# A change to a kernel

A Trainium2 kernel in Tile for eight cores. Each change is traced through the code before it is run; then its result is given, and at the end why.

## The inputs

From the reference program:

~~~python
D_MODEL = 1024
BATCH = 1
SEQ = 256
DEPTH = 1
HEAD_DIM = 64
FOX_HEADS = 8
NSA_HEADS = 8
NSA_KV_HEADS = 2
CMP_BLOCK = 32
CMP_STRIDE = 16
CMP_HIDDEN = 256
SLC_BLOCK = 64
SLC_TOPK = 16
WINDOW = 512
Q_BLOCK = 128
N_GROUPS = 4
EXPERTS_PER_GROUP = 4
N_EXPERTS = N_GROUPS * EXPERTS_PER_GROUP
TOP_K_IN_GROUP = 2
D_EXPERT = 512
RMS_EPS = 1e-6
NEG_INF = -1e30
FORCE_SCORE = 1e4
FOX_W = FOX_HEADS * HEAD_DIM
NSA_W = NSA_HEADS * HEAD_DIM
NSA_KV_W = NSA_KV_HEADS * HEAD_DIM
IN_COLS = (FOX_W, FOX_W, FOX_W, FOX_HEADS,
           NSA_W, NSA_KV_W, NSA_KV_W, NSA_KV_W, NSA_KV_W, NSA_KV_W, NSA_KV_W, 3 * NSA_HEADS,
           D_MODEL, D_MODEL)
D_IN = sum(IN_COLS)
kernel_name = "hybrid_fox_nsa_hiermoe_block"
~~~

## The kernel

This version passes the check below.

~~~python
import numpy as np
import ml_dtypes
from concourse import mybir
import concourse.bass as bass
C8 = ("core_a", "core_b", "hbm")
BF = mybir.dt.bfloat16
F16 = mybir.dt.float16
F32 = mybir.dt.float32
F32R = mybir.dt.float32r
I32 = mybir.dt.int32
ALU = mybir.AluOpType
ACTF = mybir.ActivationFunctionType
AX = mybir.AxisListType
CAP = 64
GELU_C = 0.7978845608028654
def input_shard_spec():
    return {
        "w_fox_up": (None, None, C8),
        "w_nsa_up": (None, None, C8),
        "w_out": (None, None, C8),
        "cmp_k_w1": (None, "core_b", None),
        "cmp_v_w1": (None, "core_b", None),
        "cmp_k_pos": (None, "core_b", None),
        "cmp_v_pos": (None, "core_b", None),
        "norm_ffn_g": (None, C8),
        "w_group": (None, C8, None),
        "w_router": (None, C8, None),
        "b_forget": (None, C8),
    }
def make_consts():
    i = np.arange(128)
    iota = np.broadcast_to(np.arange(64.0), (128, 64))
    end = np.arange(16) * 16 + 31
    cm = [np.where(end[None, :] > (i[:, None] + 128 * t), -1e30, 0.0) for t in range(2)]
    valid = (i[:, None] >= 31).astype(float)
    c = np.concatenate([iota, cm[0], cm[1], valid, valid * 0], axis=1)
    slopes = 2.0 ** -(np.arange(8) + 1.0)
    al = slopes[:, None] * np.concatenate([np.arange(256), end])[None, :]
    return c.astype(ml_dtypes.bfloat16), al.astype(ml_dtypes.bfloat16)
def kernel(tc, ins, outs):
    nc = tc.nc
    with tc.tile_pool(name="sb", bufs=1) as sb, \
            tc.tile_pool(name="rot", bufs=2) as rot, \
            tc.tile_pool(name="psp", bufs=8, space=bass.MemoryType.PSUM) as psp, \
            tc.manual_schedule(engines={mybir.EngineType.PE, mybir.EngineType.DVE, mybir.EngineType.Activation, mybir.EngineType.Pool, mybir.EngineType.SP}):
        body(tc, nc, ins, outs[0], sb, rot, psp)
def body(tc, nc, ins, out, sb, rot, psp):
    V, A, G, T, SY = nc.vector, nc.scalar, nc.gpsimd, nc.tensor, nc.sync
    cb_np, al_np = make_consts()
    cb_dram = nc.inline_tensor(cb_np)
    al_dram = nc.inline_tensor(al_np.astype(np.float32))
    def S(shape, dt, name):
        return sb.tile(shape, dt, name=name)
    def P(shape, dt, name):
        return psp.tile(shape, dt, name=name, tag="ps")
    hall = S([128, 8, 64], F32, "hall")
    kall = [S([65, 8, 128], F32, f"kall{t}") for t in range(2)]
    vall = S([128, 8, 128], F16, "vall")
    oall = [S([128, 8, 128], F16, f"oall{t}") for t in range(2)]
    mall = [S([128, 8, 128], F16, f"mall{t}") for t in range(2)]
    xall2 = S([128, 2, 8, 128], F16, "xall")
    xall = [xall2[:, t] for t in range(2)]
    sall = S([128, 8, 2], F32, "sall")
    yall = [S([128, 8, 64], BF, f"yall{h}") for h in range(2)]
    wr = S([128, 8, 20], BF, "wr")
    rall = [S([128, 8, 128], BF, f"rall{t}") for t in range(2)]
    with tc.collective(replica_groups=[list(range(8))],
                       shared_outs=[wr[:], hall[:], kall[0][0:64], kall[1][0:64], vall[:], oall[0][:], oall[1][:], mall[0][:], mall[1][:], xall2[:], sall[:], yall[0][:], yall[1][:], rall[0][:], rall[1][:]],
                       sems=16) as cc:
        nsem = [0]
        def gather(dst, src, pattern="R p f -> S p R f", how="repeat"):
            s = cc.sems[nsem[0]]
            nsem[0] += 1
            inc = cc.remote_dma_broadcast_einops(dst, src, remote_sem=s, **{how: pattern})
            return s, inc, dst
        def arrive(h):
            cc.wait_inc(h[0], h[1], acquire=[h[2]])
        def after(a, b, sync=True):
            tc.add_manual_dep(a.ins, b.ins.name, mybir.DependencyInfo(mybir.DependencyClass.Sync if sync else mybir.DependencyClass.NoSync, mybir.DependencyReason.DATA), reason="order")
        xt = [S([128, 1024], BF, f"x{t}") for t in range(2)]
        stg0 = S([8, 128], BF, "stg0")
        SY.dma_start(out=xt[0][:], in_=ins["x"][0, 0:128, :])
        A.dma_start(out=stg0[:], in_=ins["norm_mix_g"][0].rearrange("(a p) -> a p", p=128))
        A.dma_start(out=xt[1][:], in_=ins["x"][0, 128:256, :])
        ones = S([128, 128], BF, "ones")
        V.memset(ones[:], 1.0)
        wb = S([128, 512], BF, "wb")
        V.memset(wb[:], 0.0)
        ident = S([128, 128], BF, "ident")
        G.affine_select(ident[:], ones[:], pattern=[[-1, 128]], compare_op=ALU.is_equal, fill=0.0, base=0, channel_multiplier=1)
        ident = ident[:]
        upper = S([128, 128], BF, "upper")
        G.affine_select(upper[:], ones[:], pattern=[[1, 128]], compare_op=ALU.is_ge, fill=0.0, base=0, channel_multiplier=-1)
        upper = upper[:]
        cstrict = S([128, 128], BF, "cstrict")
        G.affine_select(cstrict[:], ones[:], pattern=[[1, 128]], compare_op=ALU.is_ge, fill=0.0, base=-1, channel_multiplier=-1)
        cstrict = cstrict[:]
        mask = S([128, 128], BF, "mask")
        G.affine_select(mask[:], wb[:, 0:128], pattern=[[-1, 128]], compare_op=ALU.is_ge, fill=-1e30, base=0, channel_multiplier=1)
        mask = mask[:]
        mhalf = S([128, 4], F32, "mhalf")
        V.memset(mhalf[:], -0.5)
        dum = S([1, 2], F32, "dum")
        V.memset(dum[:], 0.0)
        stg = S([13, 128], BF, "stg")
        V.memset(stg[:], 0.0)
        keep = S([128, 1], F32, "keep")
        V.memset(keep[:], 1.0)
        onef = S([128, 128], F32, "onef")
        V.memset(onef[:], 1.0)
        qf = S([65, 256], F32, "qf")
        kf = S([65, 256], F32, "kf")
        qn = S([65, 256], F32, "qn")
        kcn = S([65, 16], F32, "kcn")
        hpart = S([128, 64], F32, "hpart")
        V.memset(qf[64:65, :], 1.0)
        V.memset(qn[64:65, :], 1.0)
        V.memset(hpart[:], 0.0)
        A.activation(dum[:], dum[:], ACTF.Softplus)
        idf = S([128, 128], F32, "idf")
        V.tensor_copy(idf[:], ident)
        idh = S([128, 128], F16, "idh")
        V.tensor_copy(idh[:], ident)
        pid = nc.partition_id()
        grp = pid // 4
        sub = pid % 4
        W = ins["w_in"][0].rearrange("(a p) f -> p a f", p=128)
        def rsq(dst, src):
            G.tensor_tensor(dst, src, mhalf[0:src.shape[0], 0:src.shape[1]], op=ALU.pow)
        half = pid % 2
        wA = S([128, 8, 192], BF, "wA")
        wB = S([128, 8, 196], BF, "wB")
        queue = []
        def load(dst, src, depth=3):
            d = SY.dma_start(out=dst, in_=src)
            if depth and len(queue) >= depth:
                after(d, queue[-depth])
            queue.append(d)
            return d
        def win(dst, off, n, depth=0):
            load(dst, W[:, :, bass.ds(off, n)], depth)
        win(wA[:, :, 0:64], pid * 64, 64)
        win(wA[:, :, 64:128], pid * 64 + 512, 64)
        win(wB[:, :, 68:132], 2312 + 128 * sub + 64 * grp, 64)
        win(wB[:, :, 132:164], 2056 + 64 * grp + 32 * half, 32)
        win(wB[:, :, 164:196], 2184 + 64 * grp + 32 * half, 32)
        win(wB[:, :, 0:64], pid * 64 + 1544, 64)
        win(wB[:, :, 64:65], pid + 1536, 1)
        win(wB[:, :, 65:68], pid * 3 + 2824, 3)
        w1 = S([128, 2, 4, 256], BF, "w1")
        for i, n in enumerate(("cmp_k_w1", "cmp_v_w1")):
            src = ins[n][0].rearrange("(j q d) h -> q d j h", j=4, q=4)[:, bass.ds(half * 32, 32)]
            for q in range(4):
                load(w1[32 * q:32 * q + 32, i], src[q], 0)
            if i == 0:
                win(wA[:, :, 128:192], pid * 64 + 1024, 64)
                wg2 = S([128, 8, 2, 128], BF, "wg2")
                win(wg2[:, :, 0, :], pid * 128 + 2848, 128)
        w2 = S([128, 2, 2, 64], BF, "w2")
        load(w2[:, 0], ins["cmp_k_w2"][0].rearrange("(j p) h -> p j h", p=128), 0)
        load(w2[:, 1], ins["cmp_v_w2"][0].rearrange("(j p) h -> p j h", p=128), 0)
        win(wg2[:, :, 1, :], pid * 128 + 3872, 128)
        cb = S([128, cb_np.shape[1]], BF, "cb")
        SY.dma_start(out=cb[:], in_=cb_dram[:, :])
        bfor = S([128, 1], BF, "bfor")
        G.dma_start(out=bfor[:], in_=ins["b_forget"][0].partition_broadcast(128))
        for i, n in enumerate(("cmp_k_pos", "cmp_v_pos")):
            G.dma_start(out=stg[4 * i:4 * i + 4, :].rearrange("j (q d) -> j q d", q=4), in_=ins[n][0].rearrange("(j q) d -> j q d", q=4)[:, :, bass.ds(half * 32, 32)])
        for r, n in ((8, "fox_q_g"), (9, "fox_k_g"), (10, "nsa_q_g"), (11, "nsa_k_g")):
            G.dma_start(out=stg[r:r + 1, 0:64], in_=ins[n][0:1, :])
        G.dma_start(out=stg[12:13, :], in_=ins["norm_ffn_g"][0:1, :])
        for t in range(2):
            G.dma_start(out=kall[t][64:65], in_=al_dram[bass.ds(pid, 1), 128 * t:128 * t + 128].unsqueeze(1).to_broadcast([1, 8, 128]))
        G.dma_start(out=kcn[64:65, :], in_=al_dram[bass.ds(pid, 1), 256:272])
        vld = S([128, 1], F32, "vld")
        bff = S([128, 1], F32, "bff")
        G.tensor_copy(bff[:], bfor[:])
        wup = S([128, 8, 128], BF, "wup")
        wge = S([128, 2, 8, 512], BF, "wge")
        wue = S([128, 2, 8, 512], BF, "wue")
        wde = S([128, 2, 4, 1024], BF, "wde")
        chunks = []
        for e in range(2):
            for h in range(2):
                for w, n in ((wge, "w_gate"), (wue, "w_up")):
                    for q in range(2):
                        o = slice(4 * h + 2 * q, 4 * h + 2 * q + 2)
                        chunks.append((w[:, e, o], ins[n][0, bass.ds(pid * 2 + e, 1)].rearrange("e (k p) f -> p (e k) f", p=128)[:, o]))
        for f in range(4):
            for e in range(2):
                    o = slice(f, f + 1)
                    chunks.append((wde[:, e, o], ins["w_down"][0, bass.ds(pid * 2 + e, 1)].rearrange("e (k p) f -> p (e k) f", p=128)[:, o]))
        def chunk(i, gate=None, part=None):
            w, src = chunks[i]
            if part is not None:
                w, src = w[:, part:part + 1], src[:, part:part + 1]
            d = load(w, src, 4)
            if gate is not None:
                after(d, gate)
        for i in range(2):
            chunk(i)
        ccm = [cb[:, 64:80], cb[:, 80:96]]
        TT = [slice(0, 128), slice(128, 256)]
        def warm(n):
            pw = P([128, 512], F32, "pw")
            for _ in range(n):
                T.matmul(pw[:], lhsT=wb[:, 0:128], rhs=wb[:], start=True, stop=True)
        tgrp = T.partition_id() // 4
        warm(3)
        ss = S([128, 3], F32, "ss")
        sqb = S([128, 2, 1024], BF, "sqb")
        V.scalar_tensor_tensor(sqb[:, 0], xt[0][:], 1.0, xt[0][:], op0=ALU.mult, op1=ALU.mult, accum_out=ss[:, 0:1])
        A.activation(sqb[:, 1, 0:512], xt[1][:, 0:512], ACTF.Square, accum_out=ss[:, 1:2])
        pst = P([128, 8], BF, "pst")
        px = [P([128, 2, 256], BF, f"px{i}") for i in range(4)]
        T.transpose(pst[:], stg0[:], ident[0:8, 0:8])
        for t in range(2):
            for k in range(8):
                T.transpose(px[k // 2][:, k % 2, TT[t]], xt[t][:, 128 * k:128 * k + 128], ident)
        warm(1)
        gm = S([128, 8], F32, "gm")
        V.tensor_copy(gm[:], pst[:])
        hh = [S([128, 256], F16, f"hh{k}") for k in range(8)]
        hl = [S([128, 256], F16, f"hl{k}") for k in range(8)]
        V.scalar_tensor_tensor(sqb[:, 1, 512:1024], xt[1][:, 512:1024], 1.0, xt[1][:, 512:1024], op0=ALU.mult, op1=ALU.mult, accum_out=ss[:, 2:3])
        mse = S([128, 2], F32, "mse")
        rs = S([128, 2], F32, "rs")
        epx = S([128, 2], F32, "epx")
        korder = (0, 2, 4, 6, 1, 3, 5, 7)
        def low(k):
            V.scalar_tensor_tensor(hl[k][:], px[k // 2][:, k % 2], gm[:, k:k + 1], hh[k][:], op0=ALU.mult, op1=ALU.subtract)
        for i in range(9):
            if i < 8:
                k = korder[i]
                A.activation(hh[k][:], px[k // 2][:, k % 2], ACTF.Copy, scale=gm[:, k:k + 1])
            if i:
                low(korder[i - 1])
        V.tensor_tensor(ss[:, 1:2], ss[:, 1:2], ss[:, 2:3], op=ALU.add)
        V.tensor_scalar(mse[:], ss[:, 0:2], 1.0 / 1024, 1e-6, op0=ALU.mult, op1=ALU.add)
        rsq(rs[:], mse[:])
        V.tensor_scalar(epx[:], mse[:], 1e-6, None, op0=ALU.mult)
        def proj(ps, w, c0, c1, split, apart=False):
            order = [(k, t) for k in range(8) for t in range(2)] if apart else [(k, t) for t in range(2) for k in range(8)]
            for k, t in order:
                o = ps[t][:, 0:c1 - c0]
                T.matmul(o, lhsT=hh[k][:, TT[t]], rhs=w[:, k, c0:c1], start=(k == 0), stop=(k == 7 and not split))
                if split:
                    T.matmul(o, lhsT=hl[k][:, TT[t]], rhs=w[:, k, c0:c1], start=False, stop=(k == 7))
        def tiles(ps, n):
            if isinstance(ps, list):
                return [(slice(t, t + 1), ps[t][:, 0:64 * n].rearrange("p (t a b) -> p t a b", t=1, a=n)) for t in range(2)]
            return [(slice(0, 2), ps[:, :, 0:64 * n].rearrange("p t (a b) -> p t a b", a=n))]
        def scaled(ps, n, ms, name):
            z = S([128, 2, n, 64], F32, name)
            for tt, v in tiles(ps, n):
                V.tensor_tensor(z[:, tt], v, ms[:, tt].unsqueeze(3).to_broadcast([128, tt.stop - tt.start, n, 64]), op=ALU.mult)
            return z
        def turned(z, n, name):
            tr = [P([64, 256], F32, f"{name}{i}") for i in range(n)]
            for i in range(n):
                for t in range(2):
                    T.transpose(tr[i][:, TT[t]], z[:, t, i, :], idf[:])
            return [x[:] for x in tr]
        v16 = S([128, 2, 3, 64], F16, "v16")
        fy = S([128, 2], F32, "fy")
        gts = S([128, 2, 3], F32, "gts")
        pA = [P([128, 128], F32, f"pA{t}") for t in range(2)]
        pAv = P([128, 2, 64], F32, "pAv")
        pKV = [P([128, 128], F32, f"pKV{t}") for t in range(2)]
        def step(ps, w, c0, c1, i):
            k = korder[i]
            for h in (hh, hl):
                for t in range(2):
                    T.matmul(ps[t][:, 0:c1 - c0], lhsT=h[k][:, TT[t]], rhs=w[:, k, c0:c1], start=(i == 0 and h is hh), stop=(i == 7 and h is hl))
        for i in range(4):
            step(pA, wA, 0, 128, i)
        for i in range(4):
            step(pA, wA, 0, 128, i + 4)
            step(pKV, wB, 68, 196, i)
        for i in range(4, 8):
            step(pKV, wB, 68, 196, i)
        sA = S([128, 2, 2, 64], F32, "sA")
        for t in range(2):
            A.activation(sA[:, t:t + 1], pA[t][:, 0:128].rearrange("p (t a b) -> p t a b", t=1, a=2), ACTF.Square)
        def scores(q, k, t, name, m=None):
            n = 15 if m is not None else 128 * (t + 1)
            ps_ = P([128, 256], F32, name)
            if isinstance(k, int):
                for i in range(t + 1):
                    T.matmul(ps_[:, TT[i]].unsqueeze(1), lhsT=q[:, TT[t]], rhs=kall[i][:, bass.ds(tgrp * 4 + k, 1), :], start=True, stop=(i < t))
            else:
                T.matmul(ps_[:, 0:n], lhsT=q[:, TT[t]], rhs=k[:, 0:n], start=True, stop=False)
            if m is None:
                T.matmul(ps_[:, n - 128:n], lhsT=ident, rhs=mask, start=False, stop=True)
            else:
                T.matmul(ps_[:, 0:n], lhsT=ident, rhs=m[:, 0:n], start=False, stop=True)
            return ps_, n
        def soft(sc, gate):
            ps_, n = sc
            mx = rot.tile([128, 1], F32, name="mx", tag="mx", bufs=8)
            V.reduce_max(mx[:], ps_[:, 0:n], axis=AX.X, negate=True)
            sm = rot.tile([128, 1], F32, name="sm", tag="sm", bufs=8)
            pe = rot.tile([128, 256], F16, name="pe", tag="pe", bufs=8)
            A.activation(pe[:, 0:n], ps_[:, 0:n], ACTF.Exp, bias=mx[:], accum_out=sm[:])
            return pe, sm, n, gate
        def diag(p):
            pe, sm, n, gate = p
            V.reciprocal(sm[:], sm[:])
            dg = rot.tile([128, 128], F16, name="dg", tag="dg", bufs=8)
            if gate is None:
                G.tensor_scalar(dg[:], idh[:], sm[:], None, op0=ALU.mult)
            else:
                V.tensor_scalar(dg[:], idh[:], sm[:], gate, op0=ALU.mult, op1=ALU.mult)
            return pe, dg, n
        def probs_t(p, name):
            pe, dg, n = p
            pt = P([128, 2, 128], F32, name)
            pts = rot.tile([128, 2, 128], F16, name="pts", tag="pts", bufs=8)
            if n < 128:
                T.matmul(pt[0:n, 0, :], lhsT=pe[:, 0:n], rhs=dg[:], start=True, stop=True)
                V.tensor_copy(pts[0:n, 0, :], pt[0:n, 0, :])
            else:
                for kt in range(n // 128):
                    T.matmul(pt[:, kt, :], lhsT=pe[:, 128 * kt:128 * kt + 128], rhs=dg[:], start=True, stop=True)
                A.activation(pts[:, 0:n // 128], pt[:, 0:n // 128], ACTF.Copy)
            return pts
        def pv(t, i, pts, lo, first, last):
            for kt in range(t + 1):
                T.matmul(po[t][lo:lo + 64, :], lhsT=v16[:, kt, i, :], rhs=pts[:, kt, :], start=(first and kt == 0), stop=(last and kt == t))
        sg = [S([128, 256], F32, f"sg{s}") for s in range(2)]
        def zgate(s):
            pg_ = P([128, 256], F32, f"zg{s}")
            for k in range(8):
                T.matmul(pg_[:], lhsT=wg2[:, k, s, :], rhs=hh[k][:], start=(k == 0), stop=(k == 7))
            return pg_
        def zsig(s, pg_):
            V.tensor_tensor(sg[s][:], pg_[:], rsB[:], op=ALU.mult)
            A.activation(sg[s][:], sg[s][:], ACTF.Tanh, scale=0.5)
        pst2 = P([128, 16], BF, "pst2")
        T.transpose(pst2[:, 0:13], stg[:], ident[0:13, 0:13])
        pQ = P([128, 2, 68], F32, "pQ")
        proj([pQ[:, t] for t in range(2)], wB, 0, 68, True)
        msA = S([128, 2, 2], F32, "msA")
        for t in range(2):
            V.reduce_sum(msA[:, t:t + 1], sA[:, t:t + 1], axis=AX.X)
        V.scalar_tensor_tensor(msA[:], msA[:], 1.0 / 64, epx[:].unsqueeze(2).to_broadcast([128, 2, 2]), op0=ALU.mult, op1=ALU.add)
        G.tensor_tensor(msA[:], msA[:], mhalf[:, 0:1].unsqueeze(1).to_broadcast([128, 2, 2]), op=ALU.pow)
        def sumsq(ps, name):
            m = S([128, 2, 1], F32, name)
            q = S([128, 2, 64], F32, name + "q")
            for t in range(2):
                A.activation(q[:, t], ps[t], ACTF.Square, accum_out=m[:, t])
            return m
        def norm(m):
            V.scalar_tensor_tensor(m[:, :, 0], m[:, :, 0], 1.0 / 64, epx[:], op0=ALU.mult, op1=ALU.add)
            rsq(m[:, :, 0], m[:, :, 0])
        msX = sumsq([p[:, 0:64] for p in pKV], "msX")
        zc = S([128, 2, 2, 4, 32], F32, "zc")
        for t in range(2):
            V.tensor_scalar(zc[:, t], pKV[t][:, 64:128].rearrange("p (a d) -> p a d", a=2).unsqueeze(2).to_broadcast([128, 2, 4, 32]), rs[:, t:t + 1], None, op0=ALU.mult)
        gcol = S([128, 13], F32, "gcol")
        V.tensor_copy(gcol[:], pst2[:, 0:13])
        V.tensor_scalar(gcol[0:64, 8:11:2], gcol[0:64, 8:11:2], 0.125, None, op0=ALU.mult)
        posT = gcol[:, 0:8]
        gffn = gcol[:, 12:13]
        ptc = P([128, 2, 256], F32, "ptc")
        for t in range(2):
            for i in range(2):
                T.transpose(ptc[:, i, TT[t]], zc[:, t, i].rearrange("p q d -> p (q d)"), idf[:])
        norm(msX)
        zA = scaled(pA, 2, msA, "zA")
        fT = turned(zA, 2, "trA")
        msQ = sumsq([pQ[:, t, 0:64] for t in range(2)], "msQ")
        for t in range(2):
            V.scalar_tensor_tensor(fy[:, t:t + 1], pQ[:, t, 64:65], rs[:, t:t + 1], bff[:], op0=ALU.mult, op1=ALU.add)
        for t in range(2):
            V.tensor_scalar(gts[:, t, :], pQ[:, t, 65:68], rs[:, t:t + 1], 0.5, op0=ALU.mult, op1=ALU.mult)
        nlf = S([128, 2], F32, "nlf")
        A.activation(nlf[:], fy[:], ACTF.Softplus, scale=-1.0)
        A.activation(gts[:], gts[:], ACTF.Tanh)
        zX = scaled(pKV, 1, msX, "zX")
        xT = turned(zX, 1, "trX")
        norm(msQ)
        nls = S([128, 2, 2], F16, "nls")
        V.tensor_copy(nls[:, 0], nlf[:])
        V.tensor_tensor(nls[:, 1], nlf[:], nls[:, 0], op=ALU.subtract)
        ck = S([128, 2, 15, 4], F32, "ck")
        ch = S([128, 2, 15, 4], F16, "ch")
        cl = S([128, 15, 4], F16, "cl")
        later = (pid // 2) % 2
        pcv = ptc[:].rearrange("p v (n j q) -> p v n j q", j=4, q=4)
        for q in range(4):
            o = slice(32 * q, 32 * q + 32)
            V.tensor_tensor(ck[o], pcv[o, :, bass.ds(later, 15), :, q], posT[o].rearrange("p (a b) -> p a b", a=2).unsqueeze(2).to_broadcast([32, 2, 15, 4]), op=ALU.add)
        kts = [S([64, 128], F32, f"kts{t}") for t in range(2)]
        kg = []
        def send_k(t):
            if t == 0:
                kc_ = V.tensor_scalar(kts[t][:], xT[0][:, TT[t]], gcol[0:64, 11:12], None, op0=ALU.mult)
            else:
                kc_ = A.activation(kts[t][:], xT[0][:, TT[t]], ACTF.Copy, scale=gcol[0:64, 11:12])
            kg.append(gather(kall[t][0:64], kts[t][:]))
            return kc_
        after(load(wup[0:64], ins["w_fox_up"][0].rearrange("(r p) f -> p r f", p=64), 0), send_k(0))
        V.tensor_copy(ch[:], ck[:])
        V.tensor_tensor(cl[:], ck[:, 0], ch[:, 0], op=ALU.subtract)
        A.activation(kf[0:64, :], fT[1], ACTF.Copy, scale=gcol[0:64, 9:10])
        pc = P([1, 256], F32, "pc")
        for i in range(2):
            T.matmul(pc[:, 0:128], lhsT=nls[:, i, 0:1], rhs=upper, start=(i == 0), stop=(i == 1))
        for i in range(2):
            T.matmul(pc[:, 128:256], lhsT=nls[:, i, 0:1], rhs=ones[:], start=(i == 0), stop=False)
            T.matmul(pc[:, 128:256], lhsT=nls[:, i, 1:2], rhs=upper, start=False, stop=(i == 1))
        A.activation(kf[64:65, :], pc[:], ACTF.Copy)
        V.tensor_scalar(qf[0:64, :], fT[0], gcol[0:64, 8:9], None, op0=ALU.mult)
        proj([pAv[:, t] for t in range(2)], wA, 128, 192, False)
        pch = P([128, 2, 2, 16], F32, "pch")
        for kv_ in range(2):
            for c in range(2):
                ps_ = (ch[:, 0], cl[:]) if kv_ == 0 else (ch[:, 1],)
                for j in range(4):
                    for i, h in enumerate(ps_):
                        T.matmul(pch[:, kv_, c, 0:15], lhsT=w1[:, kv_, j, 128 * c:128 * c + 128], rhs=h[:, :, j], start=(j == 0 and i == 0), stop=(j == 3 and i == len(ps_) - 1))
        A.activation(hpart[:].rearrange("p (a b c) -> p a b c", a=2, b=2)[:, :, :, 0:15], pch[:, :, :, 0:15], ACTF.Copy)
        hg = gather(hall[:], hpart[:])
        send_k(1)
        zQ = scaled(pQ, 1, msQ, "zQ")
        qT = turned(zQ, 1, "trQ")
        V.tensor_scalar(qn[0:64, :], qT[0], gcol[0:64, 10:11], None, op0=ALU.mult)
        dR = S([128, 2, 128], F32, "dR")
        for t in range(2):
            V.tensor_scalar(dR[:, t], idf[:], rs[:, t:t + 1], None, op0=ALU.mult)
        vsend = S([128, 2, 64], F16, "vsend")
        for t in range(2):
            vc_ = A.activation(vsend[:, t], pKV[t][:, 0:64], ACTF.Copy, scale=rs[:, t:t + 1])
        vg = gather(vall[:], vsend[:].rearrange("p a b -> p (a b)"))
        G.tensor_copy(vld[:], cb[:, 96:97])
        brt = S([128, 20], BF, "brt")
        load(brt[:, 0:4], ins["b_group"][0].partition_broadcast(128), 0)
        load(brt[:, 4:20], ins["b_router"][0].partition_broadcast(128), 0)
        wrs = S([128, 20], BF, "wrs")
        load(wrs[:, 0:4], ins["w_group"][0], 0)
        load(wrs[:, 4:20], ins["w_router"][0], 0)
        after(load(wup[64:128], ins["w_nsa_up"][0].rearrange("(r p) f -> p r f", p=64), 0), vc_)
        wo = S([128, 8, 128], BF, "wo")
        wod = load(wo[:], ins["w_out"][0].rearrange("(r p) f -> p r f", p=128), 0)
        after(wod, vc_)
        for i in range(2, 8):
            chunk(i)
        chunk(8, None, 0)
        sf = [scores(qf, kf, t, f"sf{t}") for t in range(2)]
        for t in range(2):
            A.activation(v16[:, t, 0, :], pAv[:, t, :], ACTF.Copy, scale=rs[:, t:t + 1])
        V.tensor_scalar(gts[:], gts[:], 0.5, 0.5, op0=ALU.mult, op1=ALU.add)
        V.tensor_tensor(gts[:, 0, 0:1], gts[:, 0, 0:1], vld[:], op=ALU.mult)
        ef = [soft(sf[t], None) for t in range(2)]
        arrive(kg[0])
        s10 = scores(qn, 0, 0, "ss0")
        s20 = scores(qn, 2, 0, "sw0")
        prb = P([128, 256], F32, "prb")
        for t in range(2):
            T.matmul(prb[:, TT[t]], lhsT=onef[:], rhs=dR[:, t], start=True, stop=True)
        arrive(hg)
        g0 = zgate(0)
        rsB = S([128, 256], F32, "rsB")
        g1 = P([128, 256], F32, "zg1")
        def zpart(a, b):
            for k in range(a, b):
                T.matmul(g1[:], lhsT=wg2[:, k, 1, :], rhs=hh[k][:], start=(k == 0), stop=(k == 7))
        hs = S([128, 64], F32, "hs")
        V.tensor_reduce(hs[:], hall[:, bass.ds(grp * 4, 4), :].rearrange("p r f -> p f r"), axis=AX.X, op=ALU.add)
        h2_ = S([128, 64], F32, "h2_")
        V.scalar_tensor_tensor(h2_[:], hs[:], 0.044715, hs[:], op0=ALU.mult, op1=ALU.mult)
        V.scalar_tensor_tensor(h2_[:], h2_[:], 1.0, hs[:], op0=ALU.add, op1=ALU.mult)
        A.activation(h2_[:], h2_[:], ACTF.Tanh, scale=GELU_C)
        df = [diag(e) for e in ef]
        A.activation(rsB[:], prb[:], ACTF.Copy)
        ge = S([128, 64], F32, "ge")
        V.scalar_tensor_tensor(ge[:], h2_[:], 1.0, hs[:], op0=ALU.add, op1=ALU.mult)
        geh = S([128, 2, 2, 16], F16, "geh")
        gel = S([128, 2, 16], F16, "gel")
        ge4 = ge[:].rearrange("p (a b c) -> p a b c", a=2, b=2)
        V.tensor_scalar(geh[:], ge4, 0.5, None, op0=ALU.mult)
        V.scalar_tensor_tensor(gel[:], ge4[:, 0], 0.5, geh[:, 0], op0=ALU.mult, op1=ALU.subtract)
        pkc = P([16, 2, 64], F32, "pkc")
        for c in range(2):
            T.matmul(pkc[0:15, 0], lhsT=geh[:, 0, c, 0:15], rhs=w2[:, 0, c, :], start=(c == 0), stop=False)
            T.matmul(pkc[0:15, 0], lhsT=gel[:, c, 0:15], rhs=w2[:, 0, c, :], start=False, stop=(c == 1))
        for c in range(2):
            T.matmul(pkc[0:15, 1], lhsT=geh[:, 1, c, 0:15], rhs=w2[:, 1, c, :], start=(c == 0), stop=(c == 1))
        skc = S([16, 64], F32, "skc")
        rkc = S([16, 1], F32, "rkc")
        e10 = soft(s10, gts[:, 0, 1:2])
        A.activation(skc[0:15, :], pkc[0:15, 0], ACTF.Square, accum_out=rkc[0:15, :])
        e20 = soft(s20, gts[:, 0, 2:3])
        V.tensor_scalar(rkc[0:15, :], rkc[0:15, :], 1.0 / 64, 1e-6, op0=ALU.mult, op1=ALU.add)
        rsq(rkc[0:15, :], rkc[0:15, :])
        kc0 = S([16, 64], F32, "kc0")
        vc16 = S([16, 64], F16, "vc16")
        V.tensor_copy(kc0[0:15, :], pkc[0:15, 0])
        V.tensor_copy(vc16[0:15, :], pkc[0:15, 1])
        arrive(kg[1])
        s11 = scores(qn, 0, 1, "ss1")
        s21 = scores(qn, 2, 1, "sw1")
        zpart(0, 2)
        d10 = diag(e10)
        dk = S([16, 16], F32, "dk")
        V.tensor_scalar(dk[0:15, 0:15], idf[0:15, 0:15], rkc[0:15, :], None, op0=ALU.mult)
        e11 = soft(s11, gts[:, 1, 1:2])
        pkt = P([64, 16], F32, "pkt")
        T.matmul(pkt[:, 0:15], lhsT=kc0[0:15, :], rhs=dk[0:15, 0:15], start=True, stop=True)
        V.tensor_scalar(kcn[0:64, 0:15], pkt[:, 0:15], gcol[0:64, 11:12], None, op0=ALU.mult)
        zpart(2, 4)
        d20 = diag(e20)
        e21 = soft(s21, gts[:, 1, 2:3])
        psc = P([128, 2, 16], F32, "psc")
        for t in range(2):
            T.matmul(psc[:, t, 0:15], lhsT=qn[:, TT[t]], rhs=kcn[:, 0:15], start=True, stop=False)
            T.matmul(psc[:, t, 0:15], lhsT=ident, rhs=ccm[t][:, 0:15], start=False, stop=True)
        mx3 = S([128, 2], F32, "mx3")
        V.reduce_max(mx3[:], psc[:, :, 0:15], axis=AX.X, negate=True)
        pe3 = S([128, 2, 16], F16, "pe3")
        sm3 = S([128, 2], F32, "sm3")
        for t in range(2):
            A.activation(pe3[:, t, 0:15], psc[:, t, 0:15], ACTF.Exp, bias=mx3[:, t:t + 1], accum_out=sm3[:, t:t + 1])
        pts10 = probs_t(d10, "pt10")
        pts20 = probs_t(d20, "pt20")
        ptf = [probs_t(df[t], f"ptf{t}") for t in range(2)]
        zpart(4, 6)
        d11 = diag(e11)
        pts11 = probs_t(d11, "pt11")
        d21 = diag(e21)
        pts21 = probs_t(d21, "pt21")
        zpart(6, 8)
        V.reciprocal(sm3[:], sm3[:])
        dg3 = S([128, 2, 128], F16, "dg3")
        for t in range(2):
            V.tensor_scalar(dg3[:, t], idh[:], sm3[:, t:t + 1], gts[:, t, 0:1], op0=ALU.mult, op1=ALU.mult)
        pt3 = P([16, 2, 128], F32, "pt3")
        pts3 = S([16, 2, 128], F16, "pts3")
        for t in range(2):
            T.matmul(pt3[0:15, t, :], lhsT=pe3[:, t, 0:15], rhs=dg3[:, t], start=True, stop=True)
        A.activation(pts3[0:15], pt3[0:15], ACTF.Copy)
        arrive(vg)
        G.tensor_copy(v16[:, :, 1:3, :], vall[:, bass.ds(grp * 4 + 1, 2, 2), :].rearrange("p s (t d) -> p t s d", t=2))
        zsig(0, g0)
        zsig(1, g1)
        po = [P([128, 128], F32, f"po{t}") for t in range(2)]
        for t in range(2):
            pv(t, 0, ptf[t], 0, True, True)
        pv(0, 1, pts10, 64, True, False)
        pv(0, 2, pts20, 64, False, False)
        o16 = [S([128, 128], F16, f"o16{t}") for t in range(2)]
        oh = []
        def last(t):
            T.matmul(po[t][64:128, :], lhsT=vc16[0:15, :], rhs=pts3[0:15, t, :], start=False, stop=True)
            oc = V.tensor_scalar(o16[t][:], po[t][:], 0.5, None, op0=ALU.mult)
            oh.append(gather(oall[t][:], o16[t][:]))
            return oc
        last(0)
        pv(1, 1, pts11, 64, True, False)
        pv(1, 2, pts21, 64, False, False)
        oc = last(1)
        wh = gather(wr[:], wrs[:])
        xc = S([128, 2, 128], BF, "xc")
        for t in range(2):
            G.tensor_copy(xc[:, t], xt[t][:, bass.ds(pid * 128, 128)])
        brf = S([128, 20], F32, "brf")
        G.tensor_copy(brf[:], brt[:])
        iotaf = S([128, 64], F16, "iotaf")
        G.tensor_copy(iotaf[:], cb[:, 0:64])
        chunk(9, oc)
        chunk(10, oc)
        warm(2)
        mix = [S([128, 128], F16, f"mix{t}") for t in range(2)]
        mh = []
        for t in range(2):
            arrive(oh[t])
            pa = P([128, 128], F32, f"pa{t}")
            pb = P([128, 128], F32, f"pb{t}")
            for r in range(8):
                T.matmul(pa[:], lhsT=wup[0:64, r, :], rhs=oall[t][0:64, r, :], start=(r == 0), stop=(r == 7))
                T.matmul(pb[:], lhsT=wup[64:128, r, :], rhs=oall[t][64:128, r, :], start=(r == 0), stop=(r == 7))
            m1 = rot.tile([128, 128], F32, name="m1", tag="m1")
            m2 = rot.tile([128, 128], F32, name="m2", tag="m2")
            V.scalar_tensor_tensor(m1[:], sg[0][:, TT[t]], 1.0, pa[:], op0=ALU.add, op1=ALU.mult)
            V.scalar_tensor_tensor(m2[:], sg[1][:, TT[t]], 1.0, pb[:], op0=ALU.add, op1=ALU.mult)
            mc = V.tensor_tensor(mix[t][:], m1[:], m2[:], op=ALU.add)
            mh.append(gather(mall[t][:], mix[t][:]))
        chunk(11, mc)
        chunk(8, mc, 1)
        warm(3)
        x1 = S([128, 2, 128], F32, "x1")
        s1 = S([128, 2], F32, "s1")
        xg = [S([128, 128], F16, f"xg{t}") for t in range(2)]
        xh = []
        xgc = []
        pK = [P([128, 128], F32, f"pK{t}") for t in range(2)]
        pT = [P([128, 128], F32, f"pT{t}") for t in range(2)]
        for t in range(2):
            T.matmul(pK[t][:], lhsT=ident, rhs=xc[:, t, :], start=True, stop=False)
            T.matmul(pT[t][:], lhsT=xc[:, t, :], rhs=ident, start=True, stop=False)
        def do_k(t):
            for r in range(8):
                T.matmul(pK[t][:], lhsT=mall[t][:, r, :], rhs=wo[:, r, :], start=False, stop=(r == 7))
        def keep_x1(t):
            A.activation(x1[:, t, :], pK[t][:], ACTF.Copy)
        x1s = [S([128, 128], BF, f"x1s{t}") for t in range(2)]
        pss = P([128, 2], F32, "pss")
        def do_t(t):
            for r in range(8):
                T.matmul(pT[t][:], lhsT=wo[:, r, :], rhs=mall[t][:, r, :], start=False, stop=(r == 7))
        def send_x(t):
            xgc.append(V.tensor_scalar(xg[t][:], pT[t][:], gffn, None, op0=ALU.mult))
            xh.append(gather(xall[t][:], xg[t][:]))
        def square(t):
            A.activation(x1s[t][:], pT[t][:], ACTF.Square)
            T.matmul(pss[:, t:t + 1], lhsT=x1s[t][:], rhs=ones[:, 0:1], start=True, stop=True)
        arrive(mh[0])
        do_t(0)
        send_x(0)
        arrive(mh[1])
        do_t(1)
        square(0)
        square(1)
        A.activation(s1[:], pss[:], ACTF.Copy)
        sh = gather(sall[:], s1[:])
        send_x(1)
        for i in range(12, 24):
            chunk(i, xgc[1])
        warm(3)
        arrive(wh)
        plg = P([128, 2, 32], F32, "plg")
        xtk = [S([128, 8, 128], F16, f"xtk{t}") for t in range(2)]
        ptk = [P([128, 8, 128], F16, f"ptk{t}") for t in range(2)]
        arrive(xh[0])
        for r in range(8):
            T.matmul(plg[:, 0, 0:20], lhsT=xall[0][:, r, :], rhs=wr[:, r, :], start=(r == 0), stop=(r == 7))
        for r in range(8):
            T.transpose(ptk[0][:, r, :], xall[0][:, r, :], idh[:])
        arrive(xh[1])
        for r in range(8):
            T.matmul(plg[:, 1, 0:20], lhsT=xall[1][:, r, :], rhs=wr[:, r, :], start=(r == 0), stop=(r == 7))
        for r in range(8):
            T.transpose(ptk[1][:, r, :], xall[1][:, r, :], idh[:])
        arrive(sh)
        rt = S([128, 2], F32, "rt")
        V.tensor_reduce(rt[:], sall[:].rearrange("p r f -> p f r"), axis=AX.X, op=ALU.add)
        V.tensor_scalar(rt[:], rt[:], 1.0 / 1024, 1e-6, op0=ALU.mult, op1=ALU.add)
        rsq(rt[:], rt[:])
        A.activation(xtk[0][:], ptk[0][:], ACTF.Copy, scale=rt[:, 0:1])
        lg = S([128, 2, 20], F32, "lg")
        for t in range(2):
            V.scalar_tensor_tensor(lg[:, t], plg[:, t, 0:20], rt[:, t:t + 1], brf[:], op0=ALU.mult, op1=ALU.add)
        A.activation(xtk[1][:], ptk[1][:], ACTF.Copy, scale=rt[:, 1:2])
        gmx = S([128, 2], F32, "gmx")
        V.reduce_max(gmx[:], lg[:, :, 0:4], axis=AX.X)
        gof = S([128, 2, 4], F32, "gof")
        V.tensor_tensor(gof[:], lg[:, :, 0:4], gmx[:].unsqueeze(2).to_broadcast([128, 2, 4]), op=ALU.is_lt)
        elm = S([128, 2, 16], F32, "elm")
        V.scalar_tensor_tensor(elm[:].rearrange("p t (g e) -> p t g e", g=4), gof[:].unsqueeze(3).to_broadcast([128, 2, 4, 4]), -1e30,
                               lg[:, :, 4:20].rearrange("p t (g e) -> p t g e", g=4), op0=ALU.mult, op1=ALU.add)
        m8 = S([128, 2, 8], F32, "m8")
        for t in range(2):
            V.max(m8[:, t], elm[:, t])
        sel = S([128, 2, 16], BF, "sel")
        V.tensor_tensor(sel[:], elm[:], m8[:, :, 1:2].to_broadcast([128, 2, 16]), op=ALU.is_ge)
        for t in range(2):
            do_k(t)
        warm(1)
        ppos = P([128, 3, 16], F32, "ppos")
        T.matmul(ppos[:, 0, :], lhsT=cstrict, rhs=sel[:, 0], start=True, stop=True)
        T.matmul(ppos[:, 1, :], lhsT=ones[:], rhs=sel[:, 0], start=True, stop=False)
        T.matmul(ppos[:, 1, :], lhsT=cstrict, rhs=sel[:, 1], start=False, stop=True)
        warm(2)
        nsl = S([128, 2, 16], F32, "nsl")
        V.tensor_scalar(nsl[:], sel[:], -1000.0, 1000.0, op0=ALU.mult, op1=ALU.add)
        pown = S([128, 2, 2], F32, "pown")
        V.tensor_tensor(pown[:], nsl[:, :, bass.ds(pid * 2, 2)], ppos[:, 0:2, bass.ds(pid * 2, 2)], op=ALU.add)
        dsp = S([128, 2, 2, 64], F16, "dsp")
        V.tensor_tensor(dsp[:].rearrange("p a b c -> p (a b) c"), iotaf[:].unsqueeze(1).to_broadcast([128, 4, 64]),
                        pown[:].rearrange("p a b -> p (a b)").unsqueeze(2).to_broadcast([128, 4, 64]), op=ALU.is_equal)
        wt = S([128, 2, 16], F32, "wt")
        V.tensor_tensor(wt[:], elm[:], m8[:, :, 0:1].to_broadcast([128, 2, 16]), op=ALU.subtract)
        A.activation(wt[:], wt[:], ACTF.Exp)
        gsub = S([128, 2, 4], F32, "gsub")
        V.tensor_tensor(gsub[:], lg[:, :, 0:4], gmx[:].unsqueeze(2).to_broadcast([128, 2, 4]), op=ALU.subtract)
        A.activation(gsub[:], gsub[:], ACTF.Exp)
        xd = S([128, 8, 128], BF, "xd")
        pxd = [P([128, n, 128], F32, f"pxd{n}{i}") for i, n in enumerate((2, 2, 2, 2))]
        for i, (r0, r1) in enumerate(((0, 2), (2, 4), (4, 6), (6, 8))):
            for r in range(r0, r1):
                for t in range(2):
                    T.matmul(pxd[i][:, r - r0, :], lhsT=xtk[t][:, r, :], rhs=dsp[:, t].rearrange("p a b -> p (a b)"), start=(t == 0), stop=(t == 1))
            if i % 2:
                A.activation(xd[:, r0:r1], pxd[i][:], ACTF.Copy)
            else:
                V.tensor_copy(xd[:, r0:r1], pxd[i][:])
        pcnt = P([128, 16], F32, "pcnt")
        for t in range(2):
            T.matmul(pcnt[:], lhsT=ones[:], rhs=sel[:, t], start=(t == 0), stop=(t == 1))
        most = S([128, 1], F32, "most")
        V.reduce_max(most[:], pcnt[:], axis=AX.X)
        mosti = S([128, 1], I32, "mosti")
        V.tensor_copy(mosti[:], most[:])
        den = S([128, 2, 2], F32, "den")
        V.reduce_sum(den[:, :, 0:1], gsub[:], axis=AX.X)
        V.tensor_tensor(den[:, :, 1:2], m8[:, :, 1:2], m8[:, :, 0:1], op=ALU.subtract)
        A.activation(den[:, :, 1:2], den[:, :, 1:2], ACTF.Exp)
        V.tensor_scalar(den[:, :, 1:2], den[:, :, 1:2], 1.0, None, op0=ALU.add)
        V.tensor_tensor(den[:, :, 0:1], den[:, :, 0:1], den[:, :, 1:2], op=ALU.mult)
        for t in range(2):
            keep_x1(t)
        V.reciprocal(den[:, :, 0:1], den[:, :, 0:1])
        V.tensor_tensor(wt[:], wt[:], sel[:], op=ALU.mult)
        wth = S([128, 2, 16], F16, "wth")
        V.tensor_tensor(wth[:], wt[:], den[:, :, 0:1].to_broadcast([128, 2, 16]), op=ALU.mult)
        wown = S([128, 2, 2], F16, "wown")
        V.tensor_copy(wown[:], wth[:, :, bass.ds(pid * 2, 2)])
        posm = S([128, 2, 16], F16, "posm")
        V.tensor_tensor(posm[:], nsl[:], ppos[:, 0:2, :], op=ALU.add)
        dw = S([128, 2, 16, 64], F16, "dw")
        def dwm(t, a):
            r = slice(8 * a, 8 * a + 8)
            V.tensor_tensor(dw[:, t, r], iotaf[:].unsqueeze(1).to_broadcast([128, 8, 64]), posm[:, t, r].unsqueeze(2).to_broadcast([128, 8, 64]), op=ALU.is_equal)
        hid = S([128, 2, 4, 64], BF, "hid")
        for e in range(2):
            pg = P([128, 4, 64], F32, f"pg{e}")
            pu = [P([128, 2, 64], F32, f"pu{e}{i}") for i in range(2)]
            th = rot.tile([128, 4, 64], F32, name="th", tag="th")
            for f, k in [(f, k) for h in range(2) for f in range(4) for k in range(4 * h, 4 * h + 4)] if e == 0 else [(f, k) for f in range(4) for k in range(8)]:
                    first, final = (f + k == 0, f + k == 10) if e == 0 else (k == 0, k == 7)
                    T.matmul(pg[:, f, :], lhsT=wge[:, e, k, 128 * f:128 * f + 128], rhs=xd[:, k, 64 * e:64 * e + 64], start=first, stop=final)
            if e == 0:
                fullest = nc.values_load(mosti[0:1, 0:1], min_val=0, max_val=256)
            A.activation(th[:], pg[:], ACTF.Tanh, scale=0.5)
            V.scalar_tensor_tensor(th[:], th[:], 1.0, pg[:], op0=ALU.add, op1=ALU.mult)
            for i in range(2):
                for f in range(2 * i, 2 * i + 2):
                    for k in range(8):
                        T.matmul(pu[i][:, f % 2, :], lhsT=wue[:, e, k, 128 * f:128 * f + 128], rhs=xd[:, k, 64 * e:64 * e + 64], start=(k == 0), stop=(k == 7))
                V.scalar_tensor_tensor(hid[:, e, 2 * i:2 * i + 2], th[:, 2 * i:2 * i + 2], 0.5, pu[i][:], op0=ALU.mult, op1=ALU.mult)
            if e == 0:
                dwm(0, 0)
        pws = P([128, 2], F32, "pws")
        for t in range(2):
            T.matmul(pws[:], lhsT=dsp[:, t].rearrange("p a b -> p (a b)"), rhs=wown[:, t, :], start=(t == 0), stop=(t == 1))
        dwt = S([128, 8, 256], F16, "dwt")
        def turn_dw(t, h):
            pdw = P([128, 4, 128], F16, f"pdw{t}{h}")
            for r in range(4 * h, 4 * h + 4):
                T.transpose(pdw[:, r % 4, :], dw[:, t, 2 * r:2 * r + 2, :].rearrange("p a b -> p (a b)"), idh[:])
            if t == 0:
                A.activation(dwt[:, 4 * h:4 * h + 4, TT[t]], pdw[:], ACTF.Copy)
            else:
                V.tensor_copy(dwt[:, 4 * h:4 * h + 4, TT[t]], pdw[:])
        with tc.If(fullest > 10):
            every_expert(tc, nc, ins, pid, S, P, rt, wth, xall2, x1, keep, ident)
        wsl = S([128, 1], F32, "wsl")
        for e in range(2):
            V.tensor_copy(wsl[64 * e:64 * e + 64, :], pws[64 * e:64 * e + 64, e:e + 1])
        dwm(0, 1)
        dwm(1, 0)
        ysb = [S([128, 8, 64], BF, f"ysb{h}") for h in range(2)]
        yh = []
        py = [P([128, 256], F32, f"py{h}") for h in range(4)]
        for fs in (range(3), range(3, 4)):
            for half_ in range(2):
                for f in fs:
                    for b in range(2):
                        for e in range(2):
                            T.matmul(py[2 * half_ + b][64 * e:64 * e + 64, :].rearrange("p (a b) -> p a b", a=4), lhsT=hid[:, e, f, :],
                                     rhs=wde[:, e, f, :].rearrange("p (s h c) -> p h s c", h=2, c=64)[:, half_, 4 * b:4 * b + 4, :], start=(f == 0), stop=(f == 3))
        for h in range(4):
            src, dst = py[h][:].rearrange("p (a b) -> p a b", a=4), ysb[h // 2][:, 4 * (h % 2):4 * (h % 2) + 4]
            if h % 2 == 0:
                A.activation(dst, src, ACTF.Copy, scale=wsl[:])
            else:
                V.tensor_scalar(dst, src, wsl[:], None, op0=ALU.mult)
            if h % 2:
                yh.append(gather(yall[h // 2][:], ysb[h // 2][:], "R p S f -> S p R f", "rearrange"))
        dwm(1, 1)
        for t in range(2):
            for h in range(2):
                turn_dw(t, h)
        pr = [[P([128, 64], F32, f"pr{t}{h}") for h in range(2)] for t in range(2)]
        res = [S([128, 128], BF, f"res{t}") for t in range(2)]
        rh = []
        for t in range(2):
            for h in range(2):
                if t == 0:
                    arrive(yh[h])
                o = slice(64 * h, 64 * h + 64)
                for r in range(8):
                    T.matmul(pr[t][h][:], lhsT=dwt[:, r, TT[t]], rhs=yall[h][:, r, :], start=(r == 0), stop=(r == 7))
                V.scalar_tensor_tensor(res[t][:, o], pr[t][h][:], keep[:], x1[:, t, o], op0=ALU.mult, op1=ALU.add)
            rh.append(gather(rall[t][:], res[t][:]))
        for t in range(2):
            arrive(rh[t])
            SY.dma_start(out=out[0, 128 * t:128 * t + 128, :], in_=rall[t][:].rearrange("p r f -> p (r f)"))
def every_expert(tc, nc, ins, pid, S, P, rt, wth, xall, x1, keep, ident):
    V, A, T, SY = nc.vector, nc.scalar, nc.tensor, nc.sync
    wg = S([128, 8, 512], BF, "wgF")
    wu = S([128, 8, 512], BF, "wuF")
    wd = S([128, 4, 128], BF, "wdF")
    x = S([128, 8, 128], F16, "xF")
    r = S([128, 1], F32, "rF")
    rw = S([128, 1], F32, "rwF")
    g = S([128, 512], F32, "gF")
    u = S([128, 512], F32, "uF")
    th = S([128, 512], F32, "thF")
    hd = S([128, 512], BF, "hdF")
    ht = S([128, 4, 128], BF, "htF")
    pg = P([128, 512], F32, "pgF")
    pu = P([128, 512], F32, "puF")
    pt = P([128, 4, 128], BF, "ptF")
    py = P([128, 128], F32, "pyF")
    V.memset(keep[:], 0.0)
    with tc.For_i(0, 32, 1) as i:
        e, t = i // 2, i % 2
        SY.dma_start(out=wg[:], in_=ins["w_gate"][0, bass.ds(e, 1)].rearrange("e (k p) f -> p (e k) f", p=128))
        SY.dma_start(out=wu[:], in_=ins["w_up"][0, bass.ds(e, 1)].rearrange("e (k p) f -> p (e k) f", p=128))
        SY.dma_start(out=wd[:], in_=ins["w_down"][0, bass.ds(e, 1), :, bass.ds(pid * 128, 128)].rearrange("e (k p) f -> p (e k) f", p=128))
        V.tensor_copy(x[:], xall[:, bass.ds(t, 1)].rearrange("p t k c -> p (t k) c"))
        V.tensor_copy(r[:], rt[:, bass.ds(t, 1)])
        V.tensor_tensor(rw[:], r[:], wth[:, bass.ds(t, 1), bass.ds(e, 1)].rearrange("p t e -> p (t e)"), op=ALU.mult)
        for ps, w in ((pg, wg), (pu, wu)):
            for k in range(8):
                T.matmul(ps[:], lhsT=x[:, k, :], rhs=w[:, k, :], start=(k == 0), stop=(k == 7))
        V.tensor_scalar(g[:], pg[:], r[:], None, op0=ALU.mult)
        V.tensor_scalar(u[:], pu[:], rw[:], None, op0=ALU.mult)
        A.activation(th[:], g[:], ACTF.Tanh, scale=0.5)
        V.scalar_tensor_tensor(th[:], th[:], 1.0, g[:], op0=ALU.add, op1=ALU.mult)
        V.scalar_tensor_tensor(hd[:], th[:], 0.5, u[:], op0=ALU.mult, op1=ALU.mult)
        for f in range(4):
            T.transpose(pt[:, f, :], hd[:, 128 * f:128 * f + 128], ident)
        A.activation(ht[:], pt[:], ACTF.Copy)
        for f in range(4):
            T.matmul(py[:], lhsT=ht[:, f, :], rhs=wd[:, f, :], start=(f == 0), stop=(f == 3))
        o = x1[:, bass.ds(t, 1), :].rearrange("p t c -> p (t c)")
        V.tensor_tensor(o, py[:], o, op=ALU.add)
~~~

## The check

Each version is built for the chip and then run in the instruction-level simulator with its race detector on. The run must end, and the outputs must be finite and agree with the reference within bounds. A version can fail by a data race, a semaphore race, a deadlock, NaN or inf, wrong values, a read of memory that it has not written, or a refusal by the build. The simulator fills memory that was never written with NaN and refuses most reads of bytes that still belong to an earlier tile. Tile gives a tile its slot at its first write; tiles of one tag take their slots in the order in which the code first writes them, while other ready work may be reordered; a deadlock over slots is found when the kernel is built.

## Change 1, to the kernel above

~~~diff
--- before.py
+++ after.py
@@ -95,6 +95,8 @@
         cstrict = S([128, 128], BF, "cstrict")
         G.affine_select(cstrict[:], ones[:], pattern=[[1, 128]], compare_op=ALU.is_ge, fill=0.0, base=-1, channel_multiplier=-1)
         cstrict = cstrict[:]
+        cpos = S([128, 128], BF, "cpos")
+        G.affine_select(cpos[:], cstrict, pattern=[[1, 128]], compare_op=ALU.not_equal, fill=-1000.0, base=0, channel_multiplier=-1)
         mask = S([128, 128], BF, "mask")
         G.affine_select(mask[:], wb[:, 0:128], pattern=[[-1, 128]], compare_op=ALU.is_ge, fill=-1e30, base=0, channel_multiplier=1)
         mask = mask[:]
@@ -568,7 +570,7 @@
         brf = S([128, 20], F32, "brf")
         G.tensor_copy(brf[:], brt[:])
         iotaf = S([128, 64], F16, "iotaf")
-        G.tensor_copy(iotaf[:], cb[:, 0:64])
+        G.tensor_scalar(iotaf[:], cb[:, 0:64], -1000.0, None, op0=ALU.add)
         chunk(9, oc)
         chunk(10, oc)
         warm(2)
@@ -669,17 +671,13 @@
             do_k(t)
         warm(1)
         ppos = P([128, 3, 16], F32, "ppos")
-        T.matmul(ppos[:, 0, :], lhsT=cstrict, rhs=sel[:, 0], start=True, stop=True)
+        T.matmul(ppos[:, 0, :], lhsT=cpos[:], rhs=sel[:, 0], start=True, stop=True)
         T.matmul(ppos[:, 1, :], lhsT=ones[:], rhs=sel[:, 0], start=True, stop=False)
-        T.matmul(ppos[:, 1, :], lhsT=cstrict, rhs=sel[:, 1], start=False, stop=True)
+        T.matmul(ppos[:, 1, :], lhsT=cpos[:], rhs=sel[:, 1], start=False, stop=True)
         warm(2)
-        nsl = S([128, 2, 16], F32, "nsl")
-        V.tensor_scalar(nsl[:], sel[:], -1000.0, 1000.0, op0=ALU.mult, op1=ALU.add)
-        pown = S([128, 2, 2], F32, "pown")
-        V.tensor_tensor(pown[:], nsl[:, :, bass.ds(pid * 2, 2)], ppos[:, 0:2, bass.ds(pid * 2, 2)], op=ALU.add)
         dsp = S([128, 2, 2, 64], F16, "dsp")
-        V.tensor_tensor(dsp[:].rearrange("p a b c -> p (a b) c"), iotaf[:].unsqueeze(1).to_broadcast([128, 4, 64]),
-                        pown[:].rearrange("p a b -> p (a b)").unsqueeze(2).to_broadcast([128, 4, 64]), op=ALU.is_equal)
+        V.tensor_tensor(dsp[:], iotaf[:].unsqueeze(1).unsqueeze(1).to_broadcast([128, 2, 2, 64]),
+                        ppos[:, 0:2, bass.ds(pid * 2, 2)].unsqueeze(3).to_broadcast([128, 2, 2, 64]), op=ALU.is_equal)
         wt = S([128, 2, 16], F32, "wt")
         V.tensor_tensor(wt[:], elm[:], m8[:, :, 0:1].to_broadcast([128, 2, 16]), op=ALU.subtract)
         A.activation(wt[:], wt[:], ACTF.Exp)
@@ -707,22 +705,23 @@
         V.reduce_sum(den[:, :, 0:1], gsub[:], axis=AX.X)
         V.tensor_tensor(den[:, :, 1:2], m8[:, :, 1:2], m8[:, :, 0:1], op=ALU.subtract)
         A.activation(den[:, :, 1:2], den[:, :, 1:2], ACTF.Exp)
-        V.tensor_scalar(den[:, :, 1:2], den[:, :, 1:2], 1.0, None, op0=ALU.add)
-        V.tensor_tensor(den[:, :, 0:1], den[:, :, 0:1], den[:, :, 1:2], op=ALU.mult)
         for t in range(2):
             keep_x1(t)
-        V.reciprocal(den[:, :, 0:1], den[:, :, 0:1])
-        V.tensor_tensor(wt[:], wt[:], sel[:], op=ALU.mult)
+        G.tensor_scalar(den[:, :, 1:2], den[:, :, 1:2], 1.0, None, op0=ALU.add)
+        G.tensor_tensor(den[:, :, 0:1], den[:, :, 0:1], den[:, :, 1:2], op=ALU.mult)
+        G.tensor_tensor(wt[:], wt[:], sel[:], op=ALU.mult)
         wth = S([128, 2, 16], F16, "wth")
-        V.tensor_tensor(wth[:], wt[:], den[:, :, 0:1].to_broadcast([128, 2, 16]), op=ALU.mult)
+        G.tensor_tensor(wth[:], wt[:], den[:, :, 0:1].to_broadcast([128, 2, 16]), op=ALU.divide)
         wown = S([128, 2, 2], F16, "wown")
-        V.tensor_copy(wown[:], wth[:, :, bass.ds(pid * 2, 2)])
+        G.tensor_copy(wown[:], wth[:, :, bass.ds(pid * 2, 2)])
         posm = S([128, 2, 16], F16, "posm")
-        V.tensor_tensor(posm[:], nsl[:], ppos[:, 0:2, :], op=ALU.add)
+        V.tensor_copy(posm[:], ppos[:, 0:2, :])
         dw = S([128, 2, 16, 64], F16, "dw")
         def dwm(t, a):
             r = slice(8 * a, 8 * a + 8)
             V.tensor_tensor(dw[:, t, r], iotaf[:].unsqueeze(1).to_broadcast([128, 8, 64]), posm[:, t, r].unsqueeze(2).to_broadcast([128, 8, 64]), op=ALU.is_equal)
+        dwm(0, 0)
+        dwm(0, 1)
         hid = S([128, 2, 4, 64], BF, "hid")
         for e in range(2):
             pg = P([128, 4, 64], F32, f"pg{e}")
@@ -740,8 +739,6 @@
                     for k in range(8):
                         T.matmul(pu[i][:, f % 2, :], lhsT=wue[:, e, k, 128 * f:128 * f + 128], rhs=xd[:, k, 64 * e:64 * e + 64], start=(k == 0), stop=(k == 7))
                 V.scalar_tensor_tensor(hid[:, e, 2 * i:2 * i + 2], th[:, 2 * i:2 * i + 2], 0.5, pu[i][:], op0=ALU.mult, op1=ALU.mult)
-            if e == 0:
-                dwm(0, 0)
         pws = P([128, 2], F32, "pws")
         for t in range(2):
             T.matmul(pws[:], lhsT=dsp[:, t].rearrange("p a b -> p (a b)"), rhs=wown[:, t, :], start=(t == 0), stop=(t == 1))
@@ -750,7 +747,7 @@
             pdw = P([128, 4, 128], F16, f"pdw{t}{h}")
             for r in range(4 * h, 4 * h + 4):
                 T.transpose(pdw[:, r % 4, :], dw[:, t, 2 * r:2 * r + 2, :].rearrange("p a b -> p (a b)"), idh[:])
-            if t == 0:
+            if h == 0:
                 A.activation(dwt[:, 4 * h:4 * h + 4, TT[t]], pdw[:], ACTF.Copy)
             else:
                 V.tensor_copy(dwt[:, 4 * h:4 * h + 4, TT[t]], pdw[:])
@@ -759,8 +756,8 @@
         wsl = S([128, 1], F32, "wsl")
         for e in range(2):
             V.tensor_copy(wsl[64 * e:64 * e + 64, :], pws[64 * e:64 * e + 64, e:e + 1])
-        dwm(0, 1)
         dwm(1, 0)
+        dwm(1, 1)
         ysb = [S([128, 8, 64], BF, f"ysb{h}") for h in range(2)]
         yh = []
         py = [P([128, 256], F32, f"py{h}") for h in range(4)]
@@ -779,7 +776,6 @@
                 V.tensor_scalar(dst, src, wsl[:], None, op0=ALU.mult)
             if h % 2:
                 yh.append(gather(yall[h // 2][:], ysb[h // 2][:], "R p S f -> S p R f", "rearrange"))
-        dwm(1, 1)
         for t in range(2):
             for h in range(2):
                 turn_dw(t, h)
~~~

### Trace

1. Hunks in diff order.
 - New `cpos`, SBUF bf16 [128,128], from a Pool `affine_select` of `cstrict` (fill -1000).
 - `iotaf` becomes `G.tensor_scalar(..., -1000.0, ...add)`, F16 [128,64].
 - Both `ppos` matmuls that used `cstrict` take `cpos[:]`; `nsl` and `pown` go; `dsp` compares `iotaf` directly with the PSUM slice of `ppos`.
 - Three `den`/`wt` operations, the weight normalisation and the `wown` copy move to Pool; `reciprocal` plus multiply becomes `ALU.divide`; `keep_x1` calls now precede these.
 - `posm` is a plain copy of `ppos[:, 0:2, :]`.
 - `dwm(0,0)` and `dwm(0,1)` come before the expert loop; `dwm(1,1)` follows `dwm(1,0)` before `py`.
 - The evacuating engine of `pdw` is chosen by `h`, not `t`.

2. Content of `cpos`. The passing `ident` line keeps `ones` where p - i is equal to 0 and fills elsewhere, so the select keeps its input where the comparison holds. For `cpos` the pattern `[[1, 128]]` with multiplier -1 gives i - p, and `not_equal` keeps `cstrict` off the diagonal and puts -1000 on it. `cstrict` has i - p - 1 >= 0, which is 1 for i > p. So column i of `cpos` holds 1 for p < i, -1000 at p = i and 0 for p > i. In bf16, 1000 = 125 * 8 and 125 needs seven bits, so the fill is exact. The name `cstrict` is already an AP when it is passed. Writer and reader are both Pool instructions, and each partition is read by the core that wrote it.

3. Position arithmetic. `ppos[:, 0, :]` = transpose(cpos) times sel: for token i it is the count of earlier selections, minus 1000 if i is selected. First token, selected: -1000. Token 64 with 9 earlier selections: -991 if selected, 9 otherwise. Last token, unselected: at most 127. For slot 1, `ones[:]` adds all of tile 0, so an unselected token has at most 255 and a selected one -1000 plus at most 255. Products are integers and the sums are FP32, so nothing is rounded.

4. Does the compare still choose the same slots? `iotaf` is 0..63 less 1000, so -1000..-937; F16 holds integers to 2048 exactly, and the bf16 source holds 0..63 exactly. A selected token at position q matches slot q for q < 64, none for q >= 64. An unselected token is non-negative and matches nothing. The old form used +1000 for unselected tokens and 0 for selected ones, which gives the same matrix. `posm` in F16 holds -1000..255 exactly, so `dw` agrees as well. `iotaf` has no readers other than `dsp` and `dwm`, both shifted together.

5. PSUM flags of `ppos`. The first matmul starts and stops column group 0. The second, `start=True`, clears the bank's bits but not data, and group 0 is already closed; the third adds onto columns the second has just set. The Trainium skill's PSUM page says exactly that clearing affects bits only. The grouping is unaltered by the change.

6. Operand shapes of `dsp`. `iotaf[:].unsqueeze(1).unsqueeze(1)` is [128,1,1,64], broadcast to [128,2,2,64]. `ppos[:, 0:2, bass.ds(pid * 2, 2)]` is [128,2,2]; with `unsqueeze(3)` it broadcasts to [128,2,2,64]. Is a pattern with three free dimensions legal here? Steps 16, 1 and 0 do not merge, so three are needed. `ck` is already a `tensor_tensor` over `pcv[o, :, bass.ds(later, 15), :, q]` with a [32,2,15,4] shape that does not merge, also from PSUM at a register offset. Only one tensor input is in PSUM, inside VectorE's limit of one. For pid = 7 the slice is columns 14 and 15 of 16, in bounds. The output is in SBUF, so its F16 dtype breaks no PSUM write rule.

7. Pool operands. `den`, `wt`, `sel`, `wth` and `wown` are SBUF tiles, so the no-PSUM rule for GpSimd holds. `den[:, :, 0:1].to_broadcast([128, 2, 16])` has the form of the broadcast `mhalf` in the Pool `pow`. Could `divide` be refused there? The Trainium skill does not say which ALU operations Pool takes; the passing code runs `pow` through the same instruction, and nothing printed marks `divide` out. This remains a residual build risk. The register offset `pid * 2` on Pool resembles `pid * 128` in `xc`.

8. Values of the normalisation. `den[...,0]` is the sum of group exponentials, at least 1; `den[...,1]` becomes 1 + exp(second - first), between 1 and 2. The product is positive and finite. `wt` for experts of the excluded groups is exp of about -1e30, which is 0, and is multiplied by `sel`. Dividing in place of reciprocal and multiply differs only by rounding. No NaN source appears.

9. Order on Pool and across engines. `V.reduce_sum` writes `den[:, :, 0:1]`, and V subtract then ACT Exp write `den[:, :, 1:2]`; the Pool add, product and divide follow in program order. Each Pool instruction reads partitions its own core wrote, so the stale cross-core case does not arise. `wown` feeds the `pws` matmul and `wth` feeds `rw` on VectorE inside `tc.If`; both are tracked tile accesses, and `manual_schedule` fixes order while Tile still supplies semaphores.

10. Could the new Pool hop close a cycle? Pool waits on ACT's Exp, which waits on VectorE's subtract. VectorE continues to `posm` and `dwm(0,*)` without waiting on Pool. PE first needs Pool at `pws`, after both expert passes. ACT `keep_x1` waits only on `do_k`, earlier on PE. No edge returns from `pws` to the `den` chain.

11. PSUM slots, eight of tag `ps`. The order of first writes does not change: `ppos`, four `pxd`, `pcnt`, `pg0`, `pu`. `ppos` is released after the `posm` copy, which now waits on less than before. The two early `dwm` calls touch only SBUF and finish ahead of the first `hid` operation, so they delay `pu` evacuation but block nothing.

12. `dwm` order. Four calls cover (0,0), (0,1), (1,0), (1,1), each once, r = 0:8 or 8:16; all precede `turn_dw`. For (t=0,h=1) the transposes read experts 8..15, written by `dwm(0, 1)`; for (1,1) by `dwm(1, 1)`. Every read byte is written.

13. `pdw` evacuation. Order of tiles is 00, 01, 10, 11, with ACT taking h = 0 and VectorE h = 1. Each tile has its own bank and one reader; destinations `dwt[:, 4*h:4*h+4, TT[t]]` are disjoint. The preceding odd `py` evacuations on VectorE need only PE and `wsl`, so no wait points forward.

14. Left-over names: `nsl` and `pown` have no readers in the printed code, and `every_expert` receives neither. Space grows by 256 bytes for `cpos` and drops by 144 for the two removed tiles.

15. Weighing: values, shapes, order and slots all close. The riskiest new access is the direct `dsp` read of `ppos` at a register offset, closed by the like form of the `ck` line; Pool `divide` keeps a small chance of refusal. The forecast is a pass.

Verdict before the run: it passes the check (chance of passing: 87 in 100).

### Result

The version was refused by the build.

~~~text
AssertionError: tensor_tensor on nc.gpsimd: divide with in0 dt.float32, in1 dt.float32 and out dt.float16 has no Pool-engine datapath: with a floating-point out the Pool engine runs only pow, or add, subtract and mult on floating-point inputs (neuron-cc: NCC_IBIR766 "the Pool engine only supports pow/add/subtract/mult for float TensorTensor", or NCC_IXCG966 / NCC_IXCG083 when in0 is a 32- or 64-bit integer); use nc.vector.tensor_tensor
~~~

## Trying a fix

Step 7 of the trace reached this fault and left it as a residual build risk: float32 `wt` over float32 `den` into float16 `wth` is the message's Pool `divide`. Only pow, add, subtract and mult serve there. On Pool the reciprocal must come from those, so `rsq` and a square supply it there.

~~~diff
--- before.py
+++ after.py
@@ -712,5 +712,7 @@
         G.tensor_tensor(wt[:], wt[:], sel[:], op=ALU.mult)
         wth = S([128, 2, 16], F16, "wth")
-        G.tensor_tensor(wth[:], wt[:], den[:, :, 0:1].to_broadcast([128, 2, 16]), op=ALU.divide)
+        rsq(den[:, :, 0], den[:, :, 0])
+        G.tensor_tensor(den[:, :, 0:1], den[:, :, 0:1], den[:, :, 0:1], op=ALU.mult)
+        G.tensor_tensor(wth[:], wt[:], den[:, :, 0:1].to_broadcast([128, 2, 16]), op=ALU.mult)
         wown = S([128, 2, 2], F16, "wown")
         G.tensor_copy(wown[:], wth[:, :, bass.ds(pid * 2, 2)])
~~~

`rsq(den[:, :, 0], ...)` has the form that `norm` already uses, and its square is the reciprocal of a number of at least 1, so nothing becomes infinite and rounding stays small in float32. Every Pool `tensor_tensor` left is pow or mult on floats. No tile, PSUM slot or wait between engines is added. The remaining risk is a later line of the change that the refusal hid, such as the Pool `wown` copy. Chance of passing: 88 in 100.

The patched version passed the check.

The run confirms that `rsq`, a square and `mult` replace the `divide`, and that the rest of the change, the Pool `wown` copy included, builds and passes. It was not run on a chip. The patch cures the fault and keeps the normalisation on Pool. It gives up only the single division, for three Pool operations. It adds no wait between engines, and no other line uses `divide`.

## Why change 1 failed

The deciding rule comes from the message: with a floating-point output, a Pool `tensor_tensor` may only be a `pow`, or an add, subtract or multiply of floating-point inputs.

Before the change these lines were protected by their engine. The passing kernel took `V.reciprocal` of the denominator and multiplied on VectorE, so the Pool rule never applied to them.

On a chip. The build refuses this version, so no program exists and nothing reaches a chip.

The trace in hindsight. Step 7 reached the right line and went wrong: "the passing code runs `pow` through the same instruction, and nothing printed marks `divide` out". It let one accepted operation speak for another. `rsq` and the `msA` line show only that Pool accepts `pow`. In the kernel before the change every Pool `tensor_tensor` is a `pow`, and no engine uses `divide`, so the new operation had no precedent at all. That should have weighed far more than a small residual risk.

Step 15 repeated the slip by ranking the `dsp` read of PSUM as the riskiest access. The patched version retains that read and passes, so the run supports step 6's conclusion there. Its precedent is looser than step 6 says: in the `ck` line the last two free dimensions of the `pcv` operand have steps 16 and 4 with four elements in the inner one, so they do merge, and only the broadcast `posT` operand needs three free dimensions.

Step 11's list of first writes is incomplete: `warm(2)` also writes a `pw` tile of tag `ps`, between `ppos` and the first `pxd`. The change does not move it, so the order is still unchanged.

Step 14's figures stand as bytes per partition before any padding of tiles: 256 bytes for `cpos`, and 128 + 16 = 144 for `nsl` and `pown`.

To carry over. When a floating-point `tensor_tensor` moves from VectorE to Pool, check that very ALU operation against Pool's floating-point `tensor_tensor` list (`pow`, `add`, `subtract`, `mult`); a `pow` that builds says nothing about `divide`.
